# S5 layer with GLU, windowed attention, two SwiGLU FFNs, final norm

A Trainium2 kernel in Tile, and a series of changes to it. Each change is traced through the code, then its result is given.

The kernel carries 256 tokens of width 2048 through an S5 state-space layer with a GLU, a SwiGLU FFN, windowed attention, a second FFN and a final norm, keeping the residual in the SBUF tile `h`. Weights stream in by DMA in the order of the `W.add` calls and are split by the Scalar and Vector engines into high and low `F32R` parts, so that three matmuls make one accurate product. Matmuls accumulate in eight PSUM banks of one tag. Each FFN runs over 11 chunks: `gu` forms the gated activations, with a seven-product scheme for some weight pairs, and `down` multiplies the turned activations `ht[c]` by `w_down` into `h`. Transposes and splits are queued in the list `left` and issued between weight pieces; slots and semaphores derived from tile accesses order the engines.

## The inputs

The reference program's inputs, by name, type and shape:

~~~text
x: float32 [1, 256, 2048]
norm_mix: float32 [2, 2048]
s5_a_re: float32 [1, 128, 64]
s5_a_im: float32 [1, 128, 64]
s5_log_step: float32 [1, 128]
s5_b_re: float32 [1, 128, 64, 16]
s5_b_im: float32 [1, 128, 64, 16]
s5_c_re: float32 [1, 128, 16, 64]
s5_c_im: float32 [1, 128, 16, 64]
s5_d: float32 [1, 2048]
s5_w_glu: float32 [1, 2048, 4096]
attn_w_qkv: float32 [1, 2048, 2560]
attn_b_qkv: float32 [1, 2560]
attn_sinks: float32 [1, 32]
attn_w_o: float32 [1, 2048, 2048]
norm_ffn: float32 [2, 2048]
ffn_w_gate: float32 [2, 2048, 5632]
ffn_w_up: float32 [2, 2048, 5632]
ffn_w_down: float32 [2, 5632, 2048]
norm_final: float32 [2048]
~~~

## The kernel

This version passes the check below. Parts that the changes do not touch are left out, as marked.

~~~python
from contextlib import ExitStack
from functools import partial
import concourse.bass as bass
import concourse.tile as tile
from concourse import mybir
from concourse._compat import with_exitstack
from concourse.masks import make_identity
F32 = mybir.dt.float32
F32R = mybir.dt.float32r
I32 = mybir.dt.int32
AF = mybir.ActivationFunctionType
ALU = mybir.AluOpType
AX = mybir.AxisListType
PSUM = bass.MemoryType.PSUM
P = 128
D = 2048
T = 256
KT = D // P
NCH = D // 512
EPS = 1e-6
FF = 5632
FFC = FF // 512
PAIR_ORDER = (0, 1, 2, 3, 5, 4, 6, 7)
EARLY_SEVEN = ((0, 4), (0, 2, 6))
SEVEN = (0, 2, 3, 4, 6)
G = 128
NS = 64
GC = 16
EARLY = 4
LEAD = 20
L = 4
NK = T // L
PAIRS = G // 2
HEADS = 32
HD = 64
WIN = 128
NEG = -1.0e30
MAGIC = 12582912.0
SIN_C = (-1.66666666e-01, 8.33333097e-03, -1.98408609e-04, 2.75252571e-06, -2.38889893e-08)
COS_C = (-0.5, 4.16666665e-02, -1.38888842e-03, 2.48010396e-05, -2.75246582e-07, 1.99073248e-09)
EXP_C = (1.0, 0.5, 0.16666415, 0.04166635, 0.00837516, 0.00139411)
def bc(ap, axis, n):
    v = ap.unsqueeze(axis)
    shape = list(v.shape)
    shape[axis] = n
    return v.to_broadcast(shape)
@with_exitstack
def kernel_body(
    ctx: ExitStack,
    tc: tile.TileContext,
    x, norm_mix, a_re, a_im, log_step, b_re, b_im, c_re, c_im, d_skip, w_glu,
    w_qkv, b_qkv, sinks, w_o, norm_ffn, w_gate, w_up, w_down, norm_final, out,
):
    nc = tc.nc
    V, S, PL, PE = nc.vector, nc.scalar, nc.gpsimd, nc.tensor
    uid = [0]
    def nm(s):
        uid[0] += 1
        return f"{s}_{uid[0]}"
    x = x[0]
    out = out[0]
    cp = ctx.enter_context(tc.tile_pool(name="cp", bufs=1))
    pp = ctx.enter_context(tc.tile_pool(name="pp", bufs=4))
    wq = ctx.enter_context(tc.tile_pool(name="wq", bufs=2))
    ps = ctx.enter_context(tc.tile_pool(name="ps", bufs=8, space=PSUM))
    def bank(shape, name="ps"):
        return ps.tile(shape, F32, tag="ps", name=nm(name))
    def turned_tile(name):
        return pp.tile([P, 2, 4, T], F32R, tag="b8", name=nm(name))
    def normed_tile(name):
        return wp.tile([P, 2, 4, T], F32R, tag="xt", name=nm(name), bufs=4)
    class Weights:
        def __init__(self):
            self.src, self.raw, self.hl = [], [], []
            self.third = None
            self.pool = None
            self.used = 0
            self.limit = 0
            self.wide = None
        def add(self, *aps, seven=False, wide=False):
            self.src.append((aps, seven, wide))
        def load(self, upto):
            while len(self.raw) < min(upto, len(self.src)):
                i = len(self.raw)
                aps = self.src[i][0]
                if self.src[i][2] and i % 4 > 1 and self.pool:
                    t = self.pool.tile([P, 4, 512], F32, tag="rx", name=nm("rx"), bufs=2)
                else:
                    t = pp.tile([P, 4, 512], F32, tag="raw", name=nm("raw"), bufs=2)
                v = t.rearrange("p (k s) n -> p s k n", s=len(aps))
                for s, ap in enumerate(aps):
                    nc.sync.dma_start(v[:, s], ap.rearrange("(a p) n -> p a n", p=P))
                self.raw.append(t)
        def place(self, i):
            if i in (1, 4):
                return self.third()
            pool, n = (wp, 1) if i % 3 == 1 else (wq, 2)
            return pool.tile([P, 2, 4, 512], F32R, tag="w", name=nm("w"), bufs=n)
        def high(self, i, keep=lambda ins: ins):
            self.load(i + 1)
            w = self.place(i)
            keep(S.activation(w[:, 0], self.raw[i], AF.Copy))
            self.hl.append((w[:, 0], w[:, 1]))
        def low(self, i, keep=lambda ins: ins, e=V):
            hi, lo = self.hl[i]
            keep(e.tensor_tensor(lo, self.raw[i], hi.bitcast(F32), op=ALU.subtract))
        def sevenths(self, i):
            self.load(i + 1)
            r = self.raw[i]
            w = self.place(i)
            d = self.pool.tile([P, 2, 3, 512], F32R, tag="sd", name=nm("sd"), bufs=1)
            f = self.pool.tile([P, 4, 512], F32, tag="sf", name=nm("sf"), bufs=1)
# ... lines 113 to 119 left out
            pairs = [(d[:, 0, j], d[:, 1, j]) for j in range(3)] + [(w[:, 0, j], w[:, 1, j]) for j in range(4)]
            self.hl.append(dict(zip(("b11", "b22", "b21", "t1", "t3", "t2", "t4"), pairs)))
        def split(self, upto):
            while len(self.hl) < min(upto, len(self.src)):
                i = len(self.hl)
                if self.src[i][1]:
                    self.sevenths(i)
                else:
                    keep = tc.keep_in_program_order if i and self.src[i - 1][1] else lambda ins: ins
                    self.high(i, keep)
                    self.low(i, keep)
        def next(self):
            i = self.used
            self.used += 1
            self.split(min(i + 3, self.limit))
            n = 7 if self.src[min(i + 6, len(self.src) - 1)][2] else 5
            self.load(i + n)
            return self.hl[i]
    W = Weights()
    G_ORDER = [(0, half, q) for qs in ((0, 2), (1, 3)) for half in range(2) for q in qs]
    G_ORDER += [(c, half, q) for c in range(1, NCH) for half in range(2) for q in range(4)]
    for c, half, q in G_ORDER:
        W.add(w_glu[0, 512 * q : 512 * (q + 1), D * half + 512 * c : D * half + 512 * (c + 1)])
    TWO_ORDER = [(n, q) for n in (0, 1) for q in range(3)] + [(0, 3), (1, 3)]
    def sevens(c):
        return EARLY_SEVEN[c] if c < len(EARLY_SEVEN) else SEVEN
    def add_ffn(i):
        def gu(c):
            for p in PAIR_ORDER:
                W.add(*(w[i, 256 * p : 256 * (p + 1), 512 * c : 512 * (c + 1)] for w in (w_up, w_gate)),
                      seven=p in sevens(c), wide=True)
        def down(c):
            for n in range(NCH):
                W.add(w_down[i, 512 * c : 512 * (c + 1), 512 * n : 512 * (n + 1)], wide=True)
        ffn_order(gu, down)
    def ffn_order(gu, down):
        for c in range(FFC):
            gu(c)
            if c > 0:
                down(c - 1)
        down(FFC - 1)
    add_ffn(0)
    for c, q in [((4, 0)[n], q) for n, q in TWO_ORDER] + [(c, q) for c in (1, 2, 3) for q in range(4)]:
        W.add(w_qkv[0, 512 * q : 512 * (q + 1), 512 * c : 512 * (c + 1)])
    O_ORDER = [(n, q) for qs in ((0, 1), (2,), (3,)) for n in (0, 1) for q in qs]
    O_ORDER += [(n, q) for n in (2, 3) for q in range(4)]
    for n, q in O_ORDER:
        W.add(w_o[0, 512 * q : 512 * (q + 1), 512 * n : 512 * (n + 1)])
    add_ffn(1)
    ident = cp.tile([P, P], F32, name="ident")
    make_identity(nc, ident)
    gcol = cp.tile([P, 3, KT], F32, name="gcol")
    cp.tile([P, 16], F32, name="pad")
    left = []
    slots = []
    def s5(early_piece):
        st = ExitStack()
        with st:
            sp = st.enter_context(tc.tile_pool(name="s5", bufs=1))
            pin = tc.keep_in_program_order
            class Ordered:
                def __init__(self, e):
                    self.e, self.on = e, True
                def __getattr__(self, op):
                    f = getattr(self.e, op)
                    return (lambda *a, **k: pin(f(*a, **k))) if self.on else f
            V, S, PL, PE = (Ordered(e) for e in (nc.vector, nc.scalar, nc.gpsimd, nc.tensor))
            def big(shape, name):
                return sp.tile(shape, F32, tag="b8", name=nm(name), bufs=5)
            def lent(shape, name):
                return pp.tile(shape, F32, tag="b8", name=nm(name))
            def rows(g2):
                return slice(g2 * NS, (g2 + 1) * NS)
            Vt = [sp.tile([P, NK, 2, 32], F32, tag=f"V{hf}", name=f"V{hf}") for hf in range(2)]
            W.third = lambda: sp.tile([P, 2, 4, 512], F32R, tag="V0", name=nm("w3"))
            U = sp.tile([P, 4, 16, NK], F32, name="U")
            early = ExitStack()
            ep = early.enter_context(tc.tile_pool(name="s5early", bufs=1))
            are = sp.tile([G, NS], F32, name="are")
            aim = sp.tile([G, NS], F32, name="aim")
            ls = ep.tile([G, 1], F32, name="ls")
            nrow = ep.tile([2, D // 2], F32, name="nrow")
            Bn = ep.tile([G, 3, NS, GC], F32, name="Bn")
            Cn = pp.tile([G, GC, 2, NS], F32, tag="raw", name="Cn", bufs=2)
            xk = wq.tile([P, L, D // 2], F32, tag="w", name="xk", bufs=2)
            xs = wq.tile([P, 2, 16, 2, L, GC], F32, tag="w", name="xs", bufs=2)
# ... lines 206 to 214 left out
            drow = sp.tile([PAIRS, 32], F32, name="drow")
            nc.sync.dma_start(drow, d_skip[0].rearrange("(a b) -> a b", b=32))
            grow = sp.tile([3 * KT, P], F32, name="grow")
            for i, v in enumerate((norm_ffn[0], norm_mix[1], norm_ffn[1])):
                nc.sync.dma_start(grow[i * KT : (i + 1) * KT], v.rearrange("(a p) -> a p", p=P))
            nc.sync.dma_start(Cn[:, :, 0], c_re[0])
            nc.sync.dma_start(Cn[:, :, 1], c_im[0])
            one = sp.tile([P, NK], F32, name="one")
            V.memset(one, 1.0)
            warm = sp.tile([P, 2], F32, name="warm")
            S.activation(warm[:, 0:1], one[:, 0:1], AF.Sqrt)
            sgn = sp.tile([P, 2], F32, name="sgn")
# ... lines 227 to 229 left out
            both = sp.tile([P, NK, 2], F32, name="both")
            for i in range(2):
                V.tensor_tensor(both[:, :, i], ident[:, 0::2], ident[:, 1::2], op=ALU.add)
            sel = sp.tile([2, NK, 2], F32, name="sel")
# ... lines 234 to 236 left out
            shift = sp.tile([P, 3, 2, L, GC], F32, name="shift")
# ... lines 238 to 244 left out
            drows = sp.tile([PAIRS, 2, L, GC], F32, name="drows")
# ... lines 246 to 253 left out
            def small(shape, dt=F32):
                n_small[0] += 1
                return ep.tile(shape, dt, name=f"sm{n_small[0]}")
# ... lines 257 to 274 left out
            den, iv, v = (sp.tile(sh, F32, name=f"den{i}") for i in range(3))
            def one_over_square():
                pin(V.tensor_tensor(den, are, are, op=ALU.mult))
                pin(V.tensor_tensor(v, aim, aim, op=ALU.mult))
                V.tensor_tensor(den, den, v, op=ALU.add)
                V.reciprocal(iv, den)
# ... lines 281 to 300 left out
            LP = sp.tile([G, L, 2, NS], F32, name="LP")
# ... lines 302 to 304 left out
            def cmul(o, a, b, n):
                br = bc(b[:, 0, 0], 1, n)
                bi = bc(b[:, 0, 1], 1, n)
                t = ep.tile([G, 2, NS], F32, tag="cm", name=nm("cm"), bufs=2)[:, :n]
                u = ep.tile([G, 2, NS], F32, tag="cm", name=nm("cm"), bufs=2)[:, :n]
# ... lines 310 to 317 left out
            q_ = sp.tile([G, 2, NS], F32, name="q_")
            nr, t, u, w = (sp.tile(sh, F32, name=f"q{i}") for i in range(4))
# ... lines 320 to 329 left out
            ssq = sp.tile([P, L], F32, name="ssq")
            def squares(j):
                S.activation(U[:, j].rearrange("p a k -> p (a k)"), xk[:, j], AF.Square, accum_out=ssq[:, j : j + 1])
            B1, B2 = big([P, G, GC], "B1"), big([P, G, GC], "B2")
            def turned_b(o, i, evict):
                f = 0 if o is B1 else 1
                b = Bn[:, f : f + 2].rearrange("p r s c -> p (r s) c")
                pt = bank([P, 4, G])
                for c in range(4):
                    PE.transpose(pt[:, c], b[:, :, 4 * i + c], ident)
                evict(o[:, :, 4 * i : 4 * i + 4], pt.rearrange("p c g -> p g c"))
            def negated(o, v):
                S.activation(o, v, AF.Copy, scale=sgn[:, 1:2])
# ... lines 343 to 353 left out
            LR, LI = bank([P, 3, G], "LR"), bank([P, 3, G], "LI")
# ... lines 355 to 363 left out
            LRs = sp.tile([P, 3, G], F32, name="LRs")
            S.copy(LRs, LR)
            X = [lent([P, 16, 2, L, GC], "X") for _ in range(4)]
            def of_groups(ap, t):
                return ap.rearrange("p (h f) c -> p h f c", h=2)[:, :, 16 * t : 16 * t + 16]
            def power(ap, t, j):
                return bc(ap[:, 2 - j].rearrange("p (h f) -> p h f", h=2)[:, :, 16 * t : 16 * t + 16], 3, GC)
            def last_token(t):
                S.copy(X[t][:, :, :, 3].rearrange("p (h a) g c -> p h (a g) c", h=2), of_groups(B1, t))
            tmps = []
            def real_parts(t):
                tmps.append(big([P, 3, 2, 16, GC], "tmp"))
                for j in (2, 1, 0):
                    PL.tensor_tensor(tmps[t][:, j], power(LRs, t, j), of_groups(B1, t), op=ALU.mult)
            pas = {}
            def imag(t, j):
                pas[t, j] = bank([P, 2, 16, GC], "pa")
                V.tensor_tensor(pas[t, j], power(LI, t, j), of_groups(B2, t), op=ALU.mult)
            def token(t, j):
                V.tensor_tensor(X[t][:, :, :, j].rearrange("p a g c -> p (a g) c"),
                                pas[t, j].rearrange("p h f c -> p (h f) c"),
                                tmps[t][:, j].rearrange("p h f c -> p (h f) c"), op=ALU.add)
# ... lines 386 to 388 left out
            LPT = sp.tile([P, L, 2, PAIRS], F32, name="LPT")
# ... lines 390 to 396 left out
            r0, rv2, ry2 = (sp.tile([P, L], F32, name=f"r{i}") for i in range(3))
# ... lines 398 to 406 left out
            def scaled(hf, j, t=None):
                a = slice(0, 32) if t is None else slice(16 * t, 16 * t + 16)
                v, w = (o.rearrange("p (a c) -> p a c", c=GC)[:, a]
                        for o in (xk[:, j, 512 * hf : 512 * hf + 512], gb[hf]))
                V.scalar_tensor_tensor(xs[:, hf, :, :, j].rearrange("p a g c -> p (a g) c")[:, a],
                                       v, r0[:, j : j + 1], w, ALU.mult, ALU.mult)
# ... lines 413 to 434 left out
            lp = st.enter_context(tc.tile_pool(name="s5late", bufs=1))
            xt = {}
            def turned_x(t, b):
                px = bank([P, 4, P], "px")
                for i in range(4):
                    PE.transpose(px[:, i], X[t][:, 4 * b + i].rearrange("p g j c -> p (g j c)"), ident)
                xt[t, b] = lp.tile([P, 4, 2, NS], F32, tag="xt", name=nm("xt"), bufs=4)
                S.copy(xt[t, b].rearrange("p a r s -> p a (r s)"), px)
            pvs = {}
            def added(t, b):
                pv = pvs[t, b] = bank([P, 2, 4, NK], "pv")
                for i in range(4):
                    for ri in range(2):
                        for g2 in range(2):
                            r = rows(g2)
                            PE.matmul(pv[r, ri, i], xt[t, b][r, i, ri], U[r, t, 4 * b + i], start=True, stop=True)
            def kept(t, b, copy):
                p0 = 16 * (b // 2) + 8 * (t % 2) + 4 * (b % 2)
                copy(Vt[t // 2][:, 1:, :, p0 : p0 + 4], pvs[t, b].rearrange("p r a k -> p k r a")[:, : NK - 1])
            scan = []
            def scan_tables(hf):
                scan.append(bank([P, 2, 2, 2, 32], "scan"))
                re, im = (LPT[:, 3, ri].rearrange("p (h f a) -> p f h a", h=2, f=2)[:, hf] for ri in range(2))
                for o, v, f in ((0, re, 1.0), (1, re, 1.0), (2, im, 1.0), (3, im, -1.0)):
                    S.mul(scan[hf][:, 0, o // 2, o % 2].rearrange("p (h a) -> p h a", h=2), v, f)
            reached = [1, 1]
            def step(hf, parts=1, keep=lambda ins: ins):
                reached[hf] += 1
                k = reached[hf]
# ... lines 464 to 475 left out
            def lead(n):
                for i in range(n):
                    step(0)
# ... lines 479 to 481 left out
            def imag_and_tokens(t):
                for j in (2, 1):
                    imag(t, j)
                for j in (2, 1):
                    token(t, j)
                imag(t, 0)
                token(t, 0)
# ... lines 489 to 519 left out
            idm = sp.tile([P, GC], F32, name="idm")
# ... lines 521 to 564 left out
            dcol = lp.tile([P, PAIRS], F32, name="dcol")
            S.copy(dcol, pc)
            dd = lp.tile([P, PAIRS, GC], F32, name="dd")
# ... lines 568 to 593 left out
            def first_states(q):
# ... lines 595 to 598 left out
                for ri, l0, l1, op in ((0, lr, li, ALU.add), (1, li, lr, ALU.subtract)):
                    tmp = lp.tile([P, 16, L, GC], F32, tag="tmpT", name=nm("tmpT"))
# ... lines 601 to 622 left out
            def kernels(pks, keep=lambda ins: ins):
                ks = []
                for pk in pks:
                    k = lp.tile([P, 16, GC], F32, tag="k", name=nm("k"), bufs=4)
# ... lines 627 to 637 left out
            M = {}
            def at(pair):
                return pair % 32 // 16, pair % 16 // 8, pair // 32 * 8 + pair % 8
# ... lines 641 to 653 left out
            def copied(q, k0, k1):
                a = q // 2 * 16
                return S.copy(St[q][:, :, :, k0:k1], Vt[q % 2][:, k0:k1, :, a : a + 16].rearrange("p k r a -> p r a k"))
            gt = {}
            def outputs(q, mms=(0, 1), keep=lambda ins: ins):
                for mm in mms:
                    for i in range(4):
# ... lines 661 to 669 left out
            def activated(q, mm):
                y = lp.tile([P, L, 4, 2, GC], F32, tag="xt", name=nm("y"), bufs=4)
                for g2 in range(2):
                    S.activation(y[:, :, :, g2].rearrange("p j a c -> p a j c"),
                                 py[q][g2][:, mm].rearrange("p a (j c) -> p a j c", j=L), AF.Gelu_apprx_tanh)
                return y
            def turned(m, y, keep):
                pt = bank([P, L, 2, NK], "pt")
                for j in range(L):
# ... lines 679 to 687 left out
            def split_outputs(q, ys):
                for mm in range(2):
                    turned(2 * q + mm, ys[mm], pin)
            def end(a, b, between=lambda: None):
                outputs(a)
                ya = [activated(a, mm) for mm in range(2)]
                between()
                outputs(b, (0,))
                split_outputs(a, ya)
                outputs(b, (1,), pin)
                yb = [activated(b, mm) for mm in range(2)]
                return lambda: split_outputs(b, yb)
# ... lines 700 to 705 left out
            st0 = wq.tile([P, 2, 2, 16, NK], F32, tag="w", name="St0", bufs=2)
            St[0], St[2] = st0[:, 0], st0[:, 1]
            cuts = [0, 28, 52, 60, NK]
            def copies(qs, k1):
                for q in qs:
                    pin(copied(q, cuts[cuts.index(k1) - 1], k1))
# ... lines 712 to 722 left out
            def more(n):
                for i in range(min(n, NK - 1 - reached[1])):
                    step(1, keep=pin)
            rest = cuts[1:]
            def copies_so_far():
                while rest and rest[0] <= reached[1] + 1:
                    copies((1, 3), rest.pop(0))
            more(6)
            last = end(0, 2)
            W.low(1, pin)
            W.high(2, pin)
            more(3)
            early_piece(gt, 0, 0, last)
            W.low(2, pin)
            W.high(3, pin)
# ... lines 738 to 747 left out
            W.high(4, pin)
            last = end(1, 3, lambda: own_tokens(3))
            early_piece(gt, 1, 2, last)
            W.low(4, pin)
            W.high(5, pin)
            W.low(5, pin)
        return gt
    def rms_scale(pool, ssq, shape, keep=lambda ins: ins, between=lambda: None):
        v = pool.tile(shape, F32, tag="rv", name=nm("rv"), bufs=2)
        s = pool.tile(shape, F32, tag="rs", name=nm("rs"), bufs=2)
        y = pool.tile(shape, F32, tag="ry", name=nm("ry"), bufs=2)
        t = pool.tile(shape, F32, tag="rt", name=nm("rt"), bufs=2)
        keep(V.tensor_scalar(v, ssq, 1.0 / D, EPS, ALU.mult, ALU.add))
        S.activation(s, v, AF.Sqrt)
        between()
        keep(V.reciprocal(y, s))
        keep(V.tensor_tensor(t, y, y, op=ALU.mult))
        keep(V.scalar_tensor_tensor(t, t, -0.5, v, ALU.mult, ALU.mult))
        keep(V.scalar_tensor_tensor(y, t, 1.5, y, ALU.add, ALU.mult))
        return y
    def products(acc, xq, w, a, t, first, last, keep=lambda ins: ins, seeded=False):
        x_ = xq[:, :, a, t * P : (t + 1) * P]
        keep(PE.matmul(acc, x_[:, 0], w[0][:, a], start=first, stop=False, skip_group_check=seeded))
        PE.matmul(acc, x_[:, 0], w[1][:, a], start=False, stop=False, skip_group_check=seeded)
        PE.matmul(acc, x_[:, 1], w[0][:, a], start=False, stop=last, skip_group_check=seeded)
    def piece(acc, xq, first, last, late=None, seeded=False):
        w = W.next()
        for a in range(4):
            keep = lambda ins: ins
            if a == 2 and late:
                late()
                keep = tc.keep_in_program_order
            for t in range(2):
                products(acc[t], xq, w, a, t, first and a == 0, last and a == 3, keep, seeded)
    def linear(xt, n_pieces=None, halves=False):
        n_pieces = n_pieces or len(xt)
        acc = [bank([P, 512], "acc") for _ in range(2)]
        if halves:
            ws = [W.next() for _ in range(n_pieces)]
            for t in range(2):
                for q in range(n_pieces):
                    for a in range(4):
                        products(acc[t], xt[q], ws[q], a, t, q == 0 and a == 0, q == n_pieces - 1 and a == 3)
            return acc
        for q in range(n_pieces):
            piece(acc, xt[q], q == 0, q == n_pieces - 1)
            n = -(-len(left) // max(1, n_pieces - 1 - q))
            for _ in range(n):
                left.pop(0)()
            if slots:
                for f in slots.pop(0):
                    f()
        return acc
    def two_linear(xt):
        accs = [[bank([P, 512], "acc") for _ in range(2)] for _ in range(2)]
        for i, (n, q) in enumerate(TWO_ORDER):
            piece(accs[n], xt[q], q == 0, q == 3)
            for _ in range(-(-len(left) // max(1, 6 - i))):
                left.pop(0)()
        return accs
    def block_tile():
        return wp.tile([P, 4, T], F32, tag="bt", name=nm("bt"), bufs=1)
    dp = ctx.enter_context(tc.tile_pool(name="dp", bufs=2, space=bass.MemoryType.DRAM))
    def through_dram(o, v):
        d = dp.tile([4, P, 384], F32, name=nm("pd"), tag="pd")[:, :, : v.shape[2]]
        for t in range(4):
            nc.gpsimd.dma_start(d[t].rearrange("(q k) e -> k q e", q=4), v[32 * t : 32 * t + 32])
        nc.gpsimd.dma_start(o, d.rearrange("t p e -> p t e"))
    def act_tile():
        return wp.tile([P, 2, 512], F32, tag="act", name=nm("act"), bufs=2)
    def moved(src, land):
        v = block_tile()
        V.transpose(v.rearrange("p a t -> p (a t)").rearrange("p (q t a k) -> p t a q k", q=4, t=2, a=4),
                    src.rearrange("p t (a q k) -> p t a q k", a=4, q=4))
        through_dram(land.rearrange("p t c -> p (t c)").rearrange("p (b e) -> p b e", b=4),
                     v.rearrange("p a t -> p (a t)").rearrange("p (q e) -> p q e", q=4))
        return land.rearrange("p t c -> p (t c)").rearrange("p (b t a k) -> p b t a k", b=4, t=2, a=4)
    class Norm:
        def __init__(self, g, blocks=(), through=()):
            self.g, self.blocks, self.through = g, blocks, through
            ssq = wp.tile([P, 32], F32, tag="ssq", name=nm("ssq"), bufs=2)
            self.ssq = ssq[:, : 2 * NCH].rearrange("p (t n) -> p t n", t=2)
            self.xt, self.late = [None] * NCH, []
        def square(self, n, t, junk):
            S.activation(junk[:, t], h[:, n, t], AF.Square, accum_out=self.ssq[:, t, n : n + 1])
        def chunk(self, n, t):
            if t == 0:
                return
            land = act_tile()
            for t in range(2):
                self.square(n, t, land)
            if n in self.blocks:
                o = normed_tile("xT").rearrange("p i a t -> p (i a t)")
                left.extend([lambda: None] * 2 + [partial(self.forms, n, o, moved(h[:, n], land))])
            else:
                left.extend(self.late)
                o = self.xt[n] = normed_tile("xT")
                lv = moved(h[:, n], land)
                def split():
                    gc = gcol[:, self.g, 4 * n : 4 * n + 4]
                    for a in range(4):
                        S.activation(o[:, 0, a].rearrange("p (t b k) -> p b t k", t=2, b=4), lv[:, :, :, a], AF.Copy,
                                     scale=gc[:, a : a + 1])
                        for t in range(2):
                            hi, lo = (o[:, i, a, t * P : t * P + P].rearrange("p (b k) -> p b k", b=4)
                                      for i in range(2))
                            V.scalar_tensor_tensor(lo, lv[:, :, t, a], gc[:, a : a + 1], hi.bitcast(F32),
                                                   ALU.mult, ALU.subtract)
                self.late = [split]
                if n == NCH - 1:
                    left.extend([lambda: None] * 3 + self.late)
        def forms(self, n, o, v):
            gc = gcol[:, self.g, 4 * n : 4 * n + 4]
            self.xt[n] = []
            for j in range(2):
                part = o[:, 1024 * j : 1024 * j + 1024]
                make = self.sums if 2 * n + j in SEVEN else self.plain
                self.xt[n].append(make(n, j, part, v[:, :, :, 2 * j : 2 * j + 2], gc[:, 2 * j : 2 * j + 2]))
        def sums(self, n, j, o, v, gc):
# ... lines 867 to 869 left out
            lo = W.pool.tile([P, 8, P], F32R, tag=tag, name=nm(tag), bufs=bufs)
            f = W.pool.tile([P, 4, 512], F32, tag="u", name=nm("xf"), bufs=1)
# ... lines 872 to 884 left out
        def plain(self, n, j, o, v, gc):
            e, xt = o.rearrange("p (i a t) -> p i a t", i=2, a=2), {}
            for a in range(2):
                g = gc[:, a : a + 1]
                S.activation(e[:, 0, a].rearrange("p (t b k) -> p b t k", t=2, b=4), v[:, :, :, a], AF.Copy, scale=g)
                for t in range(2):
                    eh, el = (e[:, i, a, t * P : (t + 1) * P] for i in range(2))
                    eb = [x.rearrange("p (b k) -> p b k", b=4) for x in (eh, el)]
                    V.scalar_tensor_tensor(eb[1], v[:, :, t, a], g, eb[0].bitcast(F32), ALU.mult, ALU.subtract)
                    xt[a, t] = eh, el
            return xt
        def scale(self):
            s = wp.tile([P, 2], F32, tag="ss", name=nm("ss"), bufs=2)
            V.tensor_reduce(s, self.ssq, AX.X, ALU.add)
            return rms_scale(wp, s, [P, 2])
    class Last(Norm):
        def chunk(self, n, t):
            if n == 0 and t == 0:
                self.w = pp.tile([P, D], F32, tag="b8", name="nf")
                nc.scalar.dma_start(self.w, norm_final.unsqueeze(0).to_broadcast([P, D]))
                warm = wp.tile([P, 1], F32, name="warm")
                tc.keep_in_program_order(S.activation(warm, ident[:, 0:1], AF.Sqrt))
            if t == 0:
                self.junk = act_tile()
            self.square(n, t, self.junk)
            hc = h[:, n, t]
            wc = self.w[:, 512 * n : 512 * n + 512]
            if n < NCH - 1:
                V.tensor_tensor(hc, hc, wc, op=ALU.mult)
                return
            s = wp.tile([P, 1], F32, tag="ss", name=nm("ss"), bufs=2)
            V.tensor_reduce(s, self.ssq[:, t], AX.X, ALU.add)
            r = rms_scale(wp, s, [P, 1])
            rows = slice(t * P, (t + 1) * P)
            a, b = h[:, :2, t], h[:, 2:, t]
            o = out[rows].rearrange("p (n c) -> p n c", n=NCH)
            V.tensor_scalar(a, a, r, None, ALU.mult)
            nc.sync.dma_start(o[:, :2], a)
            S.activation(b[:, 0], b[:, 0], AF.Copy, scale=r)
            V.scalar_tensor_tensor(hc, hc, r, wc, ALU.mult, ALU.mult)
            nc.scalar.dma_start(o[:, 2:], b)
    def glu(norm):
        def load_h(c):
            for t in range(2):
                cs = slice(512 * c, 512 * c + 512)
                tc.keep_in_program_order(nc.sync.dma_start(h[:, c, t], x[t * P : (t + 1) * P, cs]))
        for c in range(NCH):
            left.append(partial(load_h, c))
            if c == 0:
                pa, pb = accs
                for _, half, q in G_ORDER[EARLY:8]:
                    piece(accs[half], gt[q], q == 0, q == 3)
                    if left:
                        left.pop(0)()
            else:
                pa = linear(gt)
                pb = linear(gt)
            act = act_tile()
            for t in range(2):
                hc = h[:, c, t]
                sg = act[:, t]
                S.activation(sg, pb[t], AF.Sigmoid)
                V.tensor_tensor(sg, pa[t], sg, op=ALU.mult)
                V.tensor_tensor(hc, hc, sg, op=ALU.add)
                norm.chunk(c, t)
    def pop_left(pieces):
        for _ in range(-(-len(left) // max(1, pieces))):
            left.pop(0)()
    def swiglu(norm, out_norm):
        ht = {}
        r = [None]
        free = []
        def three(acc, x_, w, first, last):
            PE.matmul(acc, x_[0], w[0], start=first, stop=False)
            PE.matmul(acc, x_[0], w[1], start=False, stop=False)
            PE.matmul(acc, x_[1], w[0], start=False, stop=last)
        M = {"m1": ((0, 0), "b11"), "c11": ((1, 0), "b21"), "c12": ("s4", "b22"), "c21": ((1, 1), "t4"),
             "m5": ("s1", "t1"), "m6": ("s2", "t2"), "m7": ("s3", "t3")}
        SUMS_FIRST = ("m6", "m7", "m5", "c21", "m1", "c11", "c12")
        ORDER = ("m1", "c11", "c12", "m6", "m7", "m5", "c21")
        BANKS = ("m1", "c11", "c12", "m6", "m7", "m5", "c21", "c22")
        FREED = ("m1", "m6", "m7", "m5", "c11", "c12", "c21", "c22")
        def gu(c):
            acc = {m: bank([P, 512], "acc") for m in BANKS}
            begun = set()
            us = []
            sv = sevens(c)
            last = [p for p in PAIR_ORDER if p in sv][-1]
            def to(m):
                first = m not in begun
                begun.add(m)
                return acc[m], first
            def sums():
                u = W.pool.tile([P, 4, 512], F32, tag="u", name=nm("u"), bufs=1)
                us.append(u)
                S.copy(u[:, 0], acc["m1"])
                V.tensor_tensor(u[:, 1], u[:, 0], acc["m6"], op=ALU.add)
                V.tensor_tensor(u[:, 2], u[:, 1], acc["m7"], op=ALU.add)
                V.tensor_tensor(u[:, 3], u[:, 2], acc["m5"], op=ALU.add)
                V.tensor_tensor(u[:, 1], u[:, 1], acc["m5"], op=ALU.add)
            for i, p in enumerate(PAIR_ORDER):
                w = W.next()
                xt = norm.xt[p // 2][p % 2]
                if p in sv:
                    for m in ORDER if i == 0 or PAIR_ORDER[i - 1] not in sv else SUMS_FIRST:
                        a, first = to(m)
                        x_, b = M[m]
                        three(a, xt[x_], w[b], first, m[0] == "m" and p == last)
                else:
                    for k in range(2):
                        for s, t in ((1, 0), (1, 1), (0, 0), (0, 1)):
                            a, first = to(f"c{t + 1}{2 - s}")
                            three(a, xt[k, t], [w[j][:, 2 * k + s] for j in range(2)], first, p == 7 and k == 1)
                if p == last if c > 0 else i == 5:
                    sums()
                pop_left((4 if c == 0 else 7) - i)
            (u,) = us
            if c == 0:
                r[0] = norm.scale()
            sg = act_tile()
            for t, m in enumerate(("c11", "c21")):
                V.tensor_tensor(u[:, 2 * t], u[:, 2 * t], acc[m], op=ALU.add)
                S.activation(sg[:, t], u[:, 2 * t], AF.Silu, scale=r[0][:, t : t + 1])
            for t, m in enumerate(("c12", "c22")):
                g = 1 + 2 * t
                V.tensor_tensor(u[:, g], u[:, g], acc[m], op=ALU.add)
                V.scalar_tensor_tensor(sg[:, t], u[:, g], r[0][:, t : t + 1], sg[:, t], ALU.mult, ALU.mult)
            o = turned_tile("hT")
            ht[c] = o
            free.append([acc[m] for m in FREED])
            def send():
                lv = moved(sg, act_tile())
                def split():
                    for t in range(2):
                        hi, lo = (o[:, i, :, t * P : t * P + P].rearrange("p a (b k) -> p a b k", b=4)
                                  for i in range(2))
                        v = lv[:, :, t].rearrange("p b a k -> p a b k")
                        S.activation(hi, v, AF.Copy)
                        V.tensor_tensor(lo, v, hi.bitcast(F32), op=ALU.subtract)
                left.extend([lambda: None] * 2 + [split])
            left.append(send)
        def seeded(n):
            acc = free[-1][2 * n : 2 * n + 2]
            for t in range(2):
                S.copy(acc[t], h[:, n, t])
            return acc
        def down(c):
            end = c == FFC - 1
            for n in range(NCH):
                acc = seeded(n)
                if end and out_norm.g is None and n == NCH - 1:
                    w = W.next()
                    for t in range(2):
                        for a in range(4):
                            products(acc[t], ht[c], w, a, t, False, a == 3, seeded=True)
                else:
                    piece(acc, ht[c], False, True, seeded=True)
                pop_left(NCH - n)
                for t in range(2):
                    S.copy(h[:, n, t], acc[t])
                    if end:
                        out_norm.chunk(n, t)
        ffn_order(gu, down)
    def attention(norm, out_norm, after):
        with tc.tile_pool(name="at", bufs=1) as ap:
            ji = ap.tile([P, 384], I32, name="ji")
            PL.iota(ji[:, 0:128], pattern=[[1, 128]], base=0, channel_multiplier=-1)
            PL.iota(ji[:, 128:384], pattern=[[1, 256]], base=-WIN, channel_multiplier=-1)
            nd = ap.tile([P, 384], F32, name="nd")
# ... lines 1054 to 1060 left out
            sk = ap.tile([P, HEADS], F32, name="sk")
            nc.gpsimd.dma_start(sk, sinks[0].unsqueeze(0).to_broadcast([P, HEADS]))
            def bias(c):
                b = ap.tile([P, 512], F32, tag="bias", name=nm("bias"))
                nc.sync.dma_start(b, b_qkv[0, 512 * c : 512 * c + 512].unsqueeze(0).to_broadcast([P, 512]))
                return b
            b = bias(4)
            acc, acc0 = two_linear(norm.xt)
            r = norm.scale()
            r8 = ap.tile([P, 2], F32, name="r8")
            V.tensor_scalar(r8, r, HD ** -0.5, None, ALU.mult)
            kv = ap.tile([P, 2, 512], F32, name="kv")
            for t in range(2):
                V.scalar_tensor_tensor(kv[:, t], acc[t], r[:, t : t + 1], b, ALU.mult, ALU.add)
            kT = ap.tile([P, 4, 2, P], F32, name="kT")
            def turn_k():
                for t in range(2):
                    pt = bank([HD, 4, P], "tr")
                    for c in range(4):
                        PE.transpose(pt[:, c], kv[:, t, HD * c : HD * c + HD], ident)
                    S.copy(kT[:HD, :, t], pt)
                    V.tensor_copy(kT[HD:, :, t], pt)
            turn_k()
            ot = []
            def heads(c, q):
                st = {}
                def turn_q():
                    st["qT"] = ap.tile([P, 4, 2, P], F32, tag="qT", name=nm("qT"), bufs=2)
                    for t in range(2):
                        pt = bank([P, 4, P], "tr")
                        for a in range(4):
                            PE.transpose(pt[:, a], q[:, t, a * P : (a + 1) * P], ident)
                        (S.copy if t else V.tensor_copy)(st["qT"][:, :, t], pt)
                    ot.append(turned_tile("oT"))
                def scores(g4):
                    s = ap.tile([P, 4, 384], F32, tag="sc", name=nm("sc"), bufs=2)
                    cols = ((0, slice(0, 128)), (1, slice(128, 384)))
                    mx = ap.tile([P, 4, 2], F32, tag="mx", name=nm("mx"), bufs=2)
                    for i in range(4):
                        hd = 4 * g4 + i
                        rows = slice((hd % 2) * HD, (hd % 2) * HD + HD)
                        pq = st["qT"][rows, hd // 2]
                        sp_ = bank([P, 384], "at")
                        PE.matmul(sp_[:, 0:128], pq[:, 0], kT[rows, c, 0], start=True, stop=True)
                        PE.matmul(sp_[:, 128:384], pq[:, 1], kT[rows, c].rearrange("p a b -> p (a b)"),
                                  start=True, stop=True)
                        slope = 2.0 ** (-8.0 * (8 * c + hd + 1) / HEADS)
                        V.scalar_tensor_tensor(s[:, i], nd, slope, sp_, ALU.mult, ALU.add)
# ... lines 1109 to 1113 left out
                    es = ap.tile([P, 4, 2], F32, tag="es", name=nm("es"), bufs=2)
                    V.tensor_tensor(es, mx, skb, op=ALU.add)
                    S.activation(es, es, AF.Exp)
                    sm = ap.tile([P, 4, 2], F32, tag="sm", name=nm("sm"), bufs=2)
# ... lines 1118 to 1128 left out
                def moved_s(g4):
                    v = ap.tile([P, 12, P], F32, tag="bs", name=nm("bs"))
                    V.transpose(v.rearrange("p b k -> p (b k)").rearrange("p (q b k) -> p b q k", q=4, k=32),
                                st[g4].rearrange("p i (b q k) -> p (i b) q k", b=3, q=4))
                    pT = ap.tile([P, 4, 384], F32, tag="pT", name=nm("pT"), bufs=2)
                    through_dram(pT, v.rearrange("p b k -> p (b k)").rearrange("p (q e) -> p q e", q=4))
                    pv = pT.rearrange("p t (i b k) -> p i b t k", i=4, b=3)
                    st["pT", g4] = [[pv[:, i, b3] for b3 in range(3)] for i in range(4)]
                def turned_s(g4):
                    pT = ap.tile([P, 4, 384], F32, tag="pT", name=nm("pT"), bufs=2)
                    pv = pT.rearrange("p i (b k) -> p i b k", b=3)
                    for i in range(4):
                        pt = bank([P, 3, P], "tr")
                        for b3 in range(3):
                            PE.transpose(pt[:, b3], st[g4][:, i, b3 * P : (b3 + 1) * P], ident)
                        (S.copy if i % 2 else V.tensor_copy)(pv[:, i], pt)
                    st["pT", g4] = [[pv[:, i, b3] for b3 in range(3)] for i in range(4)]
# ... lines 1146 to 1191 left out
    accs = []
    def early_piece(gt, half, q, late=None):
        if len(accs) <= half:
            accs.append([bank([P, 512], "acc") for _ in range(2)])
        piece(accs[half], gt[q], q == 0, False, late)
    gt = s5(early_piece)
    W.limit = len(W.src)
    wp = ctx.enter_context(tc.tile_pool(name="wp", bufs=1))
    h = wp.tile([P, NCH, 2, 512], F32, name="h")
    ffn = ExitStack()
    def ffn_pool():
        W.pool = ffn.enter_context(tc.tile_pool(name="ffn", bufs=1))
        W.pool.tile([P, 40], F32, name=nm("pad"))
# ... lines 1205 to 1214 left out
_INS = ["x", "norm_mix", "s5_a_re", "s5_a_im", "s5_log_step", "s5_b_re", "s5_b_im", "s5_c_re", "s5_c_im",
        "s5_d", "s5_w_glu", "attn_w_qkv", "attn_b_qkv", "attn_sinks", "attn_w_o", "norm_ffn",
        "ffn_w_gate", "ffn_w_up", "ffn_w_down", "norm_final"]
_OUTS = [((1, 256, 2048), "float32")]
def kernel(**inputs):
# ... lines 1220 to 1226 left out
    for name in _INS:
        a = _np.ascontiguousarray(inputs[name])
        arrays[f"in_{name}_dram"] = a
        args.append(nc.dram_tensor(f"in_{name}_dram", a.shape, _mybir.dt.from_np(a.dtype), kind="ExternalInput").ap())
    for i, (shape, dtype) in enumerate(_OUTS):
        dt = _mybir.dt.from_np(_np.dtype(dtype))
        args.append(nc.dram_tensor(f"out_{i}_dram", shape, dt, kind="ExternalOutput").ap())
# ... lines 1234 to 1238 left out
~~~

## The check

Each version is built for the chip and then run in the instruction-level simulator with its race detector on. The run must end, and the outputs must be finite and agree with the reference within bounds. A version can fail by a data race (a PSUM bank conflict among them), a semaphore race, a deadlock, NaN or inf, wrong values, a read of memory that it has not written, or a refusal by the build. The simulator fills memory that was never written with NaN and refuses most reads of bytes that still belong to an earlier tile. Tile gives a tile its slot at its first write; tiles of one tag take their slots in the order in which the code first writes them, while other ready work may be reordered; a deadlock over slots is found when the kernel is built.

## Change 1, to the kernel above

~~~diff
--- before.py
+++ after.py
@@ -140,6 +140,7 @@
     G_ORDER += [(c, half, q) for c in range(1, NCH) for half in range(2) for q in range(4)]
     for c, half, q in G_ORDER:
         W.add(w_glu[0, 512 * q : 512 * (q + 1), D * half + 512 * c : D * half + 512 * (c + 1)])
+    LAST_ORDER = [(n, c) for c in (FFC - 2, FFC - 1) for n in range(NCH)]
     TWO_ORDER = [(n, q) for n in (0, 1) for q in range(3)] + [(0, 3), (1, 3)]
     def sevens(c):
         return EARLY_SEVEN[c] if c < len(EARLY_SEVEN) else SEVEN
@@ -148,16 +149,21 @@
             for p in PAIR_ORDER:
                 W.add(*(w[i, 256 * p : 256 * (p + 1), 512 * c : 512 * (c + 1)] for w in (w_up, w_gate)),
                       seven=p in sevens(c), wide=True)
+        def part(n, c):
+            W.add(w_down[i, 512 * c : 512 * (c + 1), 512 * n : 512 * (n + 1)], wide=True)
         def down(c):
             for n in range(NCH):
-                W.add(w_down[i, 512 * c : 512 * (c + 1), 512 * n : 512 * (n + 1)], wide=True)
-        ffn_order(gu, down)
-    def ffn_order(gu, down):
+                part(n, c)
+        def last():
+            for n, c in LAST_ORDER:
+                part(n, c)
+        ffn_order(gu, down, last)
+    def ffn_order(gu, down, last):
         for c in range(FFC):
             gu(c)
-            if c > 0:
+            if 0 < c < FFC - 1:
                 down(c - 1)
-        down(FFC - 1)
+        last()
     add_ffn(0)
     for c, q in [((4, 0)[n], q) for n, q in TWO_ORDER] + [(c, q) for c in (1, 2, 3) for q in range(4)]:
         W.add(w_qkv[0, 512 * q : 512 * (q + 1), 512 * c : 512 * (c + 1)])
@@ -1029,22 +1035,31 @@
                 S.copy(acc[t], h[:, n, t])
             return acc
         def down(c):
-            end = c == FFC - 1
             for n in range(NCH):
                 acc = seeded(n)
-                if end and out_norm.g is None and n == NCH - 1:
+                piece(acc, ht[c], False, True, seeded=True)
+                pop_left(NCH - n)
+                for t in range(2):
+                    S.copy(h[:, n, t], acc[t])
+        def add(n, acc):
+            for t in range(2):
+                hc = h[:, n, t]
+                V.tensor_tensor(hc, hc, acc[t], op=ALU.add)
+                out_norm.chunk(n, t)
+        def last():
+            accs = [[bank([P, 512], "acc") for _ in range(2)] for _ in range(NCH)]
+            for i, (n, c) in enumerate(LAST_ORDER):
+                if out_norm.g is None and i == 2 * NCH - 1:
                     w = W.next()
                     for t in range(2):
                         for a in range(4):
-                            products(acc[t], ht[c], w, a, t, False, a == 3, seeded=True)
+                            products(accs[n][t], ht[c], w, a, t, False, a == 3)
                 else:
-                    piece(acc, ht[c], False, True, seeded=True)
-                pop_left(NCH - n)
-                for t in range(2):
-                    S.copy(h[:, n, t], acc[t])
-                    if end:
-                        out_norm.chunk(n, t)
-        ffn_order(gu, down)
+                    piece(accs[n], ht[c], c == FFC - 2, c == FFC - 1)
+                pop_left(NCH - i)
+                if c == FFC - 1:
+                    add(n, accs[n])
+        ffn_order(gu, down, last)
     def attention(norm, out_norm, after):
         with tc.tile_pool(name="at", bufs=1) as ap:
             ji = ap.tile([P, 384], I32, name="ji")
~~~

The down products of the last two FFN chunks are joined in `last`, which accumulates them in fresh PSUM banks and adds them to `h` on the Vector engine. Two things are to be checked: whether the `split` filling `ht[FFC - 1]` leaves `left` before the first `piece` that reads it, and whether all eight `accs` banks get slots and keep their sums until `add`.

`gu(10)` ends with `left.append(send)`. `left` is empty before that, because the fourth piece of `down(8)` pops the last entry, the `split` of `ht[9]`. In `last`, i=0 pops one entry, `send`, which extends `left` by two empty entries and `split`. `pop_left(NCH - i)` then takes one entry at each of i=1, 2 and 3, so `split` is issued after piece 3. The first four entries of `LAST_ORDER` have c = 9, and `ht[10]` is first read at i=4, after its writer.

`accs` asks for 4 x 2 = 8 tiles of tag "ps", which has `bufs=8`. The banks of `gu(10)` are last read in `sums()` and in the additions into `u`, none of which needs `last`, so all eight slots come free. Each `[P, 512]` F32 tile fills one 2 KiB bank, and the Trainium skill's PSUM page confines the clearing by a starting matmul to its own bank. Only c = 9 with a = 0 starts a group; c = 10 adds to it. The printed `send`, `split` and `chunk` request no bank, and every sum stays until `add` reads it.

Verdict: it passes the check.

Result: the version passed the check.

## Change 2, on top of change 1

~~~diff
--- before.py
+++ after.py
@@ -20,6 +20,7 @@
 EPS = 1e-6
 FF = 5632
 FFC = FF // 512
+FF_GROUPS = ((0, 1), (2, 3), (4, 5), (6, 7), (8, 9, 10))
 PAIR_ORDER = (0, 1, 2, 3, 5, 4, 6, 7)
 EARLY_SEVEN = ((0, 4), (0, 2, 6))
 SEVEN = (0, 2, 3, 4, 6)
@@ -140,8 +141,8 @@
     G_ORDER += [(c, half, q) for c in range(1, NCH) for half in range(2) for q in range(4)]
     for c, half, q in G_ORDER:
         W.add(w_glu[0, 512 * q : 512 * (q + 1), D * half + 512 * c : D * half + 512 * (c + 1)])
-    LAST_ORDER = [(n, c) for c in (FFC - 2, FFC - 1) for n in range(NCH)]
     TWO_ORDER = [(n, q) for n in (0, 1) for q in range(3)] + [(0, 3), (1, 3)]
+    LAST_ORDER = [(n, c) for cs in (FF_GROUPS[-1][:-1], FF_GROUPS[-1][-1:]) for n in (0, 1, 2) for c in cs]
     def sevens(c):
         return EARLY_SEVEN[c] if c < len(EARLY_SEVEN) else SEVEN
     def add_ffn(i):
@@ -151,18 +152,21 @@
                       seven=p in sevens(c), wide=True)
         def part(n, c):
             W.add(w_down[i, 512 * c : 512 * (c + 1), 512 * n : 512 * (n + 1)], wide=True)
-        def down(c):
-            for n in range(NCH):
-                part(n, c)
+        def down(g, ns):
+            for n in ns:
+                for c in FF_GROUPS[g]:
+                    part(n, c)
         def last():
             for n, c in LAST_ORDER:
                 part(n, c)
+            down(len(FF_GROUPS) - 1, (3,))
         ffn_order(gu, down, last)
     def ffn_order(gu, down, last):
-        for c in range(FFC):
-            gu(c)
-            if 0 < c < FFC - 1:
-                down(c - 1)
+        for g, chunks in enumerate(FF_GROUPS):
+            for j, c in enumerate(chunks):
+                gu(c)
+                if g > 0 and j < 2:
+                    down(g - 1, (2 * j, 2 * j + 1))
         last()
     add_ffn(0)
     for c, q in [((4, 0)[n], q) for n, q in TWO_ORDER] + [(c, q) for c in (1, 2, 3) for q in range(4)]:
@@ -784,7 +788,7 @@
                 late()
                 keep = tc.keep_in_program_order
             for t in range(2):
-                products(acc[t], xq, w, a, t, first and a == 0, last and a == 3, keep, seeded)
+                products(acc[t], xq, w, a, t, first and a == 0, last and a == 3, keep)
     def linear(xt, n_pieces=None, halves=False):
         n_pieces = n_pieces or len(xt)
         acc = [bank([P, 512], "acc") for _ in range(2)]
@@ -959,7 +963,6 @@
     def swiglu(norm, out_norm):
         ht = {}
         r = [None]
-        free = []
         def three(acc, x_, w, first, last):
             PE.matmul(acc, x_[0], w[0], start=first, stop=False)
             PE.matmul(acc, x_[0], w[1], start=False, stop=False)
@@ -969,7 +972,6 @@
         SUMS_FIRST = ("m6", "m7", "m5", "c21", "m1", "c11", "c12")
         ORDER = ("m1", "c11", "c12", "m6", "m7", "m5", "c21")
         BANKS = ("m1", "c11", "c12", "m6", "m7", "m5", "c21", "c22")
-        FREED = ("m1", "m6", "m7", "m5", "c11", "c12", "c21", "c22")
         def gu(c):
             acc = {m: bank([P, 512], "acc") for m in BANKS}
             begun = set()
@@ -1017,7 +1019,6 @@
                 V.scalar_tensor_tensor(sg[:, t], u[:, g], r[0][:, t : t + 1], sg[:, t], ALU.mult, ALU.mult)
             o = turned_tile("hT")
             ht[c] = o
-            free.append([acc[m] for m in FREED])
             def send():
                 lv = moved(sg, act_tile())
                 def split():
@@ -1029,37 +1030,40 @@
                         V.tensor_tensor(lo, v, hi.bitcast(F32), op=ALU.subtract)
                 left.extend([lambda: None] * 2 + [split])
             left.append(send)
-        def seeded(n):
-            acc = free[-1][2 * n : 2 * n + 2]
-            for t in range(2):
-                S.copy(acc[t], h[:, n, t])
-            return acc
-        def down(c):
-            for n in range(NCH):
-                acc = seeded(n)
-                piece(acc, ht[c], False, True, seeded=True)
-                pop_left(NCH - n)
-                for t in range(2):
-                    S.copy(h[:, n, t], acc[t])
-        def add(n, acc):
+        def add(n, acc, done):
             for t in range(2):
                 hc = h[:, n, t]
                 V.tensor_tensor(hc, hc, acc[t], op=ALU.add)
-                out_norm.chunk(n, t)
+                if done:
+                    out_norm.chunk(n, t)
+        def send_sums(n, acc, tmp):
+            for t in range(2):
+                S.copy(tmp[:, t], acc[t])
+            nc.gpsimd.dma_start(h[:, n], tmp, accum_op=ALU.add)
+        def down(g, ns):
+            xt = Later(ht, FF_GROUPS[g])
+            if g < len(FF_GROUPS) - 1:
+                tmp = W.pool.tile([P, 4, 512], F32, tag="u", name=nm("hs"), bufs=1)
+                for i, n in enumerate(ns):
+                    send_sums(n, linear(xt, len(FF_GROUPS[g])), tmp[:, 2 * i : 2 * i + 2])
+                return
+            end = g == len(FF_GROUPS) - 1
+            for n in ns:
+                add(n, linear(xt, len(FF_GROUPS[g]), halves=end and out_norm.g is None and n == NCH - 1), end)
         def last():
-            accs = [[bank([P, 512], "acc") for _ in range(2)] for _ in range(NCH)]
+            accs = [[bank([P, 512], "acc") for _ in range(2)] for _ in range(3)]
             for i, (n, c) in enumerate(LAST_ORDER):
-                if out_norm.g is None and i == 2 * NCH - 1:
-                    w = W.next()
-                    for t in range(2):
-                        for a in range(4):
-                            products(accs[n][t], ht[c], w, a, t, False, a == 3)
-                else:
-                    piece(accs[n], ht[c], c == FFC - 2, c == FFC - 1)
-                pop_left(NCH - i)
-                if c == FFC - 1:
-                    add(n, accs[n])
+                piece(accs[n], ht[c], c == FF_GROUPS[-1][0], c == FF_GROUPS[-1][-1])
+                pop_left(4 - i)
+                if c == FF_GROUPS[-1][-1]:
+                    add(n, accs[n], True)
+            down(len(FF_GROUPS) - 1, (3,))
         ffn_order(gu, down, last)
+    class Later:
+        def __init__(self, d, keys):
+            self.d, self.keys = d, keys
+        def __getitem__(self, i):
+            return self.d[self.keys[i]]
     def attention(norm, out_norm, after):
         with tc.tile_pool(name="at", bufs=1) as ap:
             ji = ap.tile([P, 384], I32, name="ji")
~~~

The down products now run per group in `FF_GROUPS`, with each earlier group's sums copied to `tmp` and added into `h` by an accumulating DMA. Two things are to be checked: whether the four `b8` slots hold every `ht` tile until its last reader, and whether `tmp` and the `u` of `gu` can take turns in one slot while the DMAs into `h` stay ordered.

`turned_tile("hT")` uses tag "b8" with four slots, taken when `split` first writes. From chunk 2 to 9, `split` is popped in the first `linear` of the `down` call after `gu(c)`: its two pieces pop one entry, then three. `ht[3]` is thus written beside `ht[0]`, `ht[1]` and `ht[2]`, which makes four. `down(0, (2, 3))` holds the last readers of `ht[0]` and `ht[1]`, and `ht[4]` is written after it. `ht[9]` likewise joins 6, 7 and 8. `ht[10]` joins 8 and 9, and where `out_norm` is `Last`, its "b8" tile `nf` is the fourth; the `split` of `ht[10]` is popped at i=3 of `last`, and `ht[10]` is first read at i=6.

From `gu(2)` on, `u` and `tmp` alternate in the one "u" slot. The end of `gu` last reads `u`, before `send_sums` writes `tmp`. The two DMAs that last read `tmp` depend on its copies and earlier accesses of `h`, none of which needs the next `u`, so that `u` gets its slot. One call's DMAs touch different columns `n`. A later DMA or `add` on the same column has a tracked dependency, giving the completion wait that the Trainium skill's DMA page requires. That page ties accumulation to GpSimd, which issues them.

Verdict: it passes the check.

Result: the version passed the check.

## Change 3, on top of change 1

~~~diff
--- before.py
+++ after.py
@@ -140,7 +140,7 @@
     G_ORDER += [(c, half, q) for c in range(1, NCH) for half in range(2) for q in range(4)]
     for c, half, q in G_ORDER:
         W.add(w_glu[0, 512 * q : 512 * (q + 1), D * half + 512 * c : D * half + 512 * (c + 1)])
-    LAST_ORDER = [(n, c) for c in (FFC - 2, FFC - 1) for n in range(NCH)]
+    LAST_ORDER = [(n, c) for c in (FFC - 2, FFC - 1) for n in (0, 1, 2)] + [(3, FFC - 2), (3, FFC - 1)]
     TWO_ORDER = [(n, q) for n in (0, 1) for q in range(3)] + [(0, 3), (1, 3)]
     def sevens(c):
         return EARLY_SEVEN[c] if c < len(EARLY_SEVEN) else SEVEN
~~~

`LAST_ORDER` is reordered so that both chunks of column block 3 come after the other three blocks are finished. Two things are to be checked: whether `pop_left(NCH - i)` runs the `split` that writes `ht[FFC - 1]` before the first `piece` that reads it, and whether index `2 * NCH - 1` and the `W.add` sequence still match the pieces that `last` consumes.

After `gu(10)`, `left` holds only `send`. In `last`, each `piece` is issued first and `pop_left(NCH - i)` follows it. i=0 pops `send`, which extends `left` by two empty entries and `split`; i=1 pops ceil(3/3) = 1 entry and i=2 pops ceil(2/2) = 1, leaving `split` alone. `LAST_ORDER` now begins (0, 9), (1, 9), (2, 9), (0, 10), so the piece at i=3 reads `ht[10]`. Only the `pop_left(1)` after that piece pops `split`.

The matmuls of `products` on `ht[10]` are therefore issued before `S.activation(hi, v, AF.Copy)` writes it. With no earlier writer they have no wait on `ht[10]`, and the tile takes its "b8" slot only at that later write. Ten earlier `hT` tiles have gone through the tag's four slots, so the read meets bytes that belong to one of those. On the chip, `accs[0]` would receive stale products.

The second place holds. Entry 2 * 4 - 1 = 7 is still (3, 10), both `last` functions walk the same list, and (3, 9) at i=6 opens `accs[3]`. The early read of `ht[10]` decides.

Verdict: it reads memory that it has not written, or goes out of bounds.

Result: the version read memory that it had not written, or went out of bounds.

~~~text
RuntimeError: Attempt to read data for sbuf tensor hT_797_7744 (id: 637) accessed memory that's potentially conflicting with
  - hT_605_5990 (line 69, id: 481)
~~~
